# A change to a kernel

A Trainium2 kernel in Tile for eight cores. Each change is traced through the code before it is run; then its result is given, and at the end why.

## The inputs

From the reference program:

~~~python
D_MODEL = 1024
BATCH = 1
SEQ = 256
DEPTH = 2
GRID_W = 64
N_MEM = 256
HEAD_DIM = 64
NORM_EPS = 1e-6
MEM_HEADS = 4
MEM_DIM = MEM_HEADS * HEAD_DIM
MIX_DIM = D_MODEL - MEM_DIM
NA_HEADS = MIX_DIM // HEAD_DIM
NA_WIN_H = 8
NA_WIN_W = 16
NA_QBLK_W = 16
NA_KBLK_W = NA_QBLK_W + NA_WIN_W
NA_IN = 3 * MIX_DIM + MEM_DIM
GLA_HEADS = 4
GLA_DK = MIX_DIM // 2 // GLA_HEADS
GLA_DV = MIX_DIM // GLA_HEADS
GLA_GATE_RANK = 16
GLA_TAU = 16.0
GLA_CHUNK = 64
GLA_IN = 2 * GLA_HEADS * GLA_DK + 2 * MIX_DIM + 2 * GLA_GATE_RANK + MEM_DIM
N_GROUPS = 4
EXPERTS_PER_GROUP = 8
N_EXPERTS = N_GROUPS * EXPERTS_PER_GROUP
TOP_K = 2
EXPERT_FF = 512
MOE_BLOCK = 256
N_NA_LAYERS = (DEPTH + 1) // 2
N_GLA_LAYERS = DEPTH // 2
kernel_name = "hybrid_na_gla_hmoe_encoder"
_drawn_inputs = setup_float32
def setup_float32(seed: int = 0) -> dict:
    key = jax.random.key(0)
    ks = jax.random.split(key, 21)
    nrm = lambda k, shape, s: jax.random.normal(k, shape, jnp.float32) * s
    D = D_MODEL
    return {
        "x": nrm(ks[0], (BATCH, SEQ, D), 1.0),
        "mem": nrm(ks[1], (BATCH, N_MEM, D), 1.0),
        "mem_norm": 1.0 + nrm(ks[2], (D,), 0.02),
        "final_norm": 1.0 + nrm(ks[3], (D,), 0.02),
        "norm_mix": 1.0 + nrm(ks[4], (DEPTH, D), 0.02),
        "norm_ffn": 1.0 + nrm(ks[5], (DEPTH, D), 0.02),
        "w_mem_kv": nrm(ks[6], (DEPTH, D, 2 * MEM_DIM), D ** -0.5),
        "w_out": nrm(ks[7], (DEPTH, D, D), D ** -0.5),
        "na_w_in": nrm(ks[8], (N_NA_LAYERS, D, NA_IN), D ** -0.5),
        "na_rpb": nrm(ks[9], (N_NA_LAYERS, NA_HEADS, 2 * NA_WIN_H - 1, 2 * NA_WIN_W - 1), 0.1),
        "gla_w_in": nrm(ks[10], (N_GLA_LAYERS, D, GLA_IN), D ** -0.5),
        "gla_gate_up": nrm(ks[11], (N_GLA_LAYERS, 2, GLA_GATE_RANK, GLA_HEADS * GLA_DK), GLA_GATE_RANK ** -0.5),
        "gla_gate_bias": nrm(ks[12], (N_GLA_LAYERS, 2, GLA_HEADS * GLA_DK), 0.1),
        "gla_out_norm": 1.0 + nrm(ks[13], (N_GLA_LAYERS, GLA_DV), 0.02),
        "moe_w_group": nrm(ks[14], (DEPTH, D, N_GROUPS), D ** -0.5),
        "moe_b_group": nrm(ks[15], (DEPTH, N_GROUPS), 0.01),
        "moe_w_router": nrm(ks[16], (DEPTH, D, N_EXPERTS), D ** -0.5),
        "moe_b_router": nrm(ks[17], (DEPTH, N_EXPERTS), 0.01),
        "moe_w1": nrm(ks[18], (DEPTH, N_EXPERTS, D, EXPERT_FF), D ** -0.5),
        "moe_w3": nrm(ks[19], (DEPTH, N_EXPERTS, D, EXPERT_FF), D ** -0.5),
        "moe_w2": nrm(ks[20], (DEPTH, N_EXPERTS, EXPERT_FF, D), EXPERT_FF ** -0.5),
    }
def setup_float32(seed=0):
    import zlib
    import numpy as np
    out = dict(_drawn_inputs(seed))
    spreads = {}
    factors = {'mem_norm': 8.0,
     'final_norm': 27.043,
     'moe_b_group': 29.672,
     'na_rpb': 4.206,
     'gla_gate_up': 4.6,
     'gla_gate_bias': 8.0,
     'gla_out_norm': 31.44,
     'moe_b_router': 8.0,
     'norm_ffn': 2.672}
    for name, (base, spread) in spreads.items():
        noise = np.random.default_rng([zlib.crc32(name.encode()), seed]).standard_normal(out[name].shape)
        drawn = base * np.exp(spread * noise) if base else spread * noise
        out[name] = __import__('jax').numpy.asarray(drawn.astype(out[name].dtype))
    for name, factor in factors.items():
        out[name] = (out[name] * factor).astype(out[name].dtype)
    return out
def setup_inputs():
    return {k: jnp.asarray(v).astype(jnp.bfloat16) for k, v in setup_float32(0).items()}
~~~

## The kernel

This version passes the check below. Parts that the changes do not touch are left out, as marked.

~~~python
import numpy as np
from concourse import mybir
import concourse.bass as bass
A8 = ("core_a", "core_b", "hbm")
BF, F32, F16 = mybir.dt.bfloat16, mybir.dt.float32, mybir.dt.float16
AF = mybir.ActivationFunctionType
OP = mybir.AluOpType
X = mybir.AxisListType.X
G8 = [list(range(8))]
EPS = 1e-6
NEG = -30000.0
def input_shard_spec():
    return {
        "moe_w1": (None, A8, None, None),
        "moe_w3": (None, A8, None, None),
        "moe_w2": (None, A8, None, None),
        "w_out": (None, None, A8),
        "moe_w_group": (None, A8, None),
        "moe_w_router": (None, A8, None),
    }
def _consts():
    i = np.arange(128)
# ... lines 23 to 27 left out
    maskrev = np.concatenate([m[::-1], m[::-1]], 0)
    U = (i[:, None] < i[None, :]).astype(np.float32)
    iota = np.tile(np.arange(32, dtype=np.float32)[None, :] - 64.0, (128, 1))
    blk = (i[:, None] // 32 == np.arange(4)[None, :]).astype(np.float32)
    after = (c[None, :] >= i[:, None] % 64).astype(np.float32)
    before = (c[None, :] <= i[:, None] % 64).astype(np.float32)
    a = np.concatenate([ident, maskrev, ident[::-1]], 1)
    b = np.concatenate([U, iota, blk, after, before], 1)
    import ml_dtypes
    return a.astype(ml_dtypes.bfloat16), b.astype(ml_dtypes.bfloat16)
def kernel(tc, ins, outs):
    with tc.manual_schedule():
        _program(tc, ins, outs)
def _program(tc, ins, outs):
    nc = tc.nc
    V, S, P, T, SY = nc.vector, nc.scalar, nc.gpsimd, nc.tensor, nc.sync
    ET = mybir.EngineType
    ENGINES = [ET.PE, ET.Activation, ET.DVE, ET.SP, ET.Pool]
    SYNC = mybir.DependencyInfo(mybir.DependencyClass.Sync, mybir.DependencyReason.DATA)
    ca, cb = _consts()
    dca = nc.inline_tensor(ca, name="cst_a")
    dcb = nc.inline_tensor(cb, name="cst_b")
    with (
        tc.tile_pool(name="sb", bufs=1) as sb,
        tc.tile_pool(name="wt", bufs=4) as wt,
        tc.tile_pool(name="ps", bufs=8, space=bass.MemoryType.PSUM) as pp,
    ):
        def t(shape, dt, name, tag=None):
            return sb.tile(shape, dt, name=name, tag=tag or name)
        def ps(shape, dt, name):
            return pp.tile(shape, dt, name=name, tag="ps")
        wz = t([128, 512], BF, "wz")
        V.memset(wz[:], 0.0)
        def warm(n):
            w = ps([128, 512], F32, "w")
            for _ in range(n):
                T.matmul(w[:], wz[:, 0:128], wz[:], start=True, stop=True)
        xm = t([128, 2, 2, 1024], BF, "xm")
        x, mem = xm[:, 0], xm[:, 1]
        CA = t([128, 448], BF, "CA")
        CB = t([128, 292], BF, "CB")
        grow = t([40, 128], BF, "grow")
        xv = ins["x"][0].rearrange("(i p) d -> p i d", p=128)
        mv_ = ins["mem"][0].rearrange("(i p) d -> p i d", p=128)
        SY.dma_start(out=x[:, 0], in_=xv[:, 0])
        S.dma_start(out=CA[:, 0:320], in_=dca[:, :])
        S.preload_act_table_set("natural_log_exp_and_others")
        SY.dma_start(out=x[:, 1], in_=xv[:, 1])
        SY.dma_start(out=mem, in_=mv_)
        P.dma_start(out=grow[0:16, :], in_=ins["norm_mix"][:].rearrange("l (k p) -> (l k) p", p=128))
        P.dma_start(out=grow[16:32, :], in_=ins["norm_ffn"][:].rearrange("l (k p) -> (l k) p", p=128))
        P.dma_start(out=grow[32:40, :], in_=ins["mem_norm"][:].rearrange("(k p) -> k p", p=128))
        pid = SY.partition_id()
        pidv = V.partition_id()
        pidp = P.partition_id()
        pidt = T.partition_id()
        wq = t([128, 8, 128], BF, "wq")
        wkk = t([128, 8, 128], BF, "wkk")
        wv = t([128, 8, 128], BF, "wv")
        naw = ins["na_w_in"][0].rearrange("(k p) f -> p k f", p=128)
        mkw = ins["w_mem_kv"][:].rearrange("l (k p) f -> l p k f", p=128)
        hi6t = (pidt + 2) // 8
        mo = (pid % 2) * 128
        no = (pid % 6) * 128
        with tc.If(pid < 6) as cmp:
            SY.dma_start(out=wq[:], in_=naw[:, :, bass.ds(no, 128)])
            SY.dma_start(out=wkk[:], in_=naw[:, :, bass.ds(no + 768, 128)])
            SY.dma_start(out=wv[:], in_=naw[:, :, bass.ds(no + 1536, 128)])
        with cmp.Else():
            SY.dma_start(out=wq[:], in_=naw[:, :, bass.ds(mo + 2304, 128)])
            SY.dma_start(out=wkk[:], in_=mkw[0][:, :, bass.ds(mo, 128)])
            SY.dma_start(out=wv[:], in_=mkw[0][:, :, bass.ds(mo + 256, 128)])
        rb = t([128, 2, 256], BF, "rb")
        h0 = (pid % 6) * 2
        rp = ins["na_rpb"][:].flatten()
        for u in range(2):
            win_ = rp[bass.ds(h0 * 465 + (4 + u) * 31 - 48, 800)]
            win_ = bass.AP(win_.tensor, win_.offset, [[1, 64], [465, 2], [1, 256]])
            SY.dma_start(out=rb[64 * u:64 * u + 64], in_=win_)
        SY.dma_start(out=CB[:], in_=dcb[:, :])
        wo0 = t([128, 8, 128], BF, "wo0")
        SY.dma_start(out=wo0[:], in_=ins["w_out"][0].rearrange("(k p) f -> p k f", p=128))
        wrt = t([128, 2, 36], BF, "wrt")
        P.dma_start(out=wrt[:, :, 0:4], in_=ins["moe_w_group"][:].rearrange("l p f -> p l f"))
        P.dma_start(out=wrt[:, :, 4:36], in_=ins["moe_w_router"][:].rearrange("l p f -> p l f"))
        hdp = pidp // 2
        rbias = t([128, 2, 12], BF, "rbias")
        P.dma_start(out=rbias[:, :, 0:4], in_=ins["moe_b_group"][:].unsqueeze(0).to_broadcast([128, 2, 4]))
        P.dma_start(out=rbias[:, :, 4:12], in_=ins["moe_b_router"][:, bass.ds(hdp * 8, 8)].unsqueeze(0).to_broadcast([128, 2, 8]))
        ident = CA[:, 0:128]
        mask = CA[:, 128:192]
        Um = CB[:, 0:128]
        iota = CB[:, 128:160]
        blk = CB[:, 160:164]
        after, before = CB[:, 164:228], CB[:, 228:292]
        onesb = t([128, 128], BF, "onesb")
        MU = t([128, 2, 256], BF, "MU")
        W1, W3, W2 = {}, {}, {}
        flight = []
        DEPTH = 4
        def wload(dst, src, after=None):
            d = SY.dma_start(out=dst, in_=src)
            if after is not None:
                tc.add_manual_dep(d.ins, after.ins.name, SYNC, reason="load behind the exchange")
            if len(flight) >= DEPTH:
                tc.add_manual_dep(d.ins, flight[-DEPTH].name, SYNC, reason="bounded weight loads in flight")
            flight.append(d.ins)
        def load_experts(l, after=None):
            for nm, D in (("w1", W1), ("w3", W3)):
                for e in range(4):
                    D[l, e] = wt.tile([128, 8, 512], BF, name=nm)
                for h in range(4):
                    for e in range(4):
                        wsrc = ins["moe_" + nm][l, e].rearrange("(k p) f -> p k f", p=128)
                        wload(D[l, e][:, 2 * h:2 * h + 2], wsrc[:, 2 * h:2 * h + 2], after)
                        after = None
            for e in range(4):
                W2[l, e] = wt.tile([128, 4, 1024], BF, name="w2")
            for f0, f1, c0, c1 in ((0, 2, 0, 512), (2, 4, 0, 512), (0, 4, 512, 768), (0, 4, 768, 1024)):
                for e in range(4):
                    wsrc = ins["moe_w2"][l, e].rearrange("(k p) f -> p k f", p=128)
                    wload(W2[l, e][:, f0:f1, c0:c1], wsrc[:, f0:f1, c0:c1])
        load_experts(0)
        wl = t([128, 8, 640], BF, "wl")
        glw = ins["gla_w_in"][0].rearrange("(k p) f -> p k f", p=128)
        hd = pid // 2
        wmk = t([128, 8, 96], BF, "wmk", "wq")
        wload(wl[:, :, 0:96], glw[:, :, bass.ds(hd * 96, 96)])
        wload(wmk[:, :, 0:64], mkw[1][:, :, bass.ds(hd * 64, 64)])
        wload(wl[:, :, 96:192], glw[:, :, bass.ds(hd * 96 + 384, 96)])
        wload(wmk[:, :, 64:96], mkw[1][:, :, bass.ds(pid * 32 + 256, 32)])
        wload(wl[:, :, 544:608], glw[:, :, bass.ds(hd * 64 + 2336, 64)])
        wload(wl[:, :, 608:640], glw[:, :, 2304:2336])
        wo1 = t([128, 8, 128], BF, "wo1", "wo0")
        w1o = ins["w_out"][1]
        def load_mixer_kv(after):
            wload(wl[:, :, 192:448], glw[:, :, bass.ds(hd * 192 + 768, 256)], after)
            wload(wl[:, :, 448:544], glw[:, :, bass.ds(pid * 96 + 1536, 96)])
            wload(wo1[0:96, :, :], w1o[0:768, :].rearrange("(k p) f -> p k f", p=96))
            wload(wo1[96:128, :, :], w1o[768:1024, :].rearrange("(k p) f -> p k f", p=32))
        gub = t([64, 2, 96], BF, "gub")
        gu = t([64, 2, 96], F16, "gu")
        P.memset(gub[:], 0.0)
        pmx = [t([128, 10], BF, f"pmx{l}") for l in range(2)]
        for l in range(2):
            P.memset(pmx[l][:, 9:10], 0.0)
        for u in range(2):
            P.dma_start(out=gub[32 * u:32 * u + 16, 0, :], in_=ins["gla_gate_up"][0, 0, :, bass.ds(hdp * 96, 96)])
            P.dma_start(out=gub[32 * u + 16:32 * u + 32, 1, :], in_=ins["gla_gate_up"][0, 1, :, bass.ds(hdp * 96, 96)])
        gbb = t([1, 2, 96], BF, "gbb")
        P.dma_start(out=gbb[:], in_=ins["gla_gate_bias"][:, :, bass.ds(hdp * 96, 96)])
        onb = t([128, 96], BF, "onb")
        P.dma_start(out=onb[:], in_=ins["gla_out_norm"][:, bass.ds((pidp % 2) * 96, 96)].to_broadcast([128, 96]))
        P.memset(onesb[:], 1.0)
        P.memset(MU[:], 1.0)
        for ch in range(4):
            pu = slice(64 * (ch % 2), 64 * (ch % 2) + 64)
            P.tensor_copy(MU[pu, ch // 2, 64 * ch:64 * ch + 64], after[pu])
        fnb = t([128, 128], BF, "fnb")
        P.dma_start(out=fnb[:], in_=ins["final_norm"][bass.ds(pidp * 128, 128)].unsqueeze(0).to_broadcast([128, 128]))
        epst = t([128, 1], F32, "epst")
        V.memset(epst[:], EPS)
        onesf = t([128, 128], F32, "onesf")
        V.memset(onesf[:], 1.0)
        onesr = t([1, 256], BF, "onesr")
        V.memset(onesr[:], 1.0)
        V.memset(CA[:, 320:448], 0.0)
        identf = t([128, 128], F32, "identf")
        V.tensor_copy(identf[:], ident)
        warm(7)
        gT_ps = ps([128, 40], BF, "gT_ps")
        T.transpose(gT_ps[:], grow[:], ident[0:40, 0:40])
        gT = t([128, 40], F32, "gT")
        V.tensor_copy(gT[:], gT_ps[:])
        gmix0, gffn, gmem = gT[:, 0:8], (gT[:, 16:24], gT[:, 24:32]), gT[:, 32:40]
        hi6v = (pidv + 2) // 8
        junk = t([128, 1024], F32, "junk")
        junk2 = t([128, 256], F32, "junk2")
        ssq = t([128, 4], F32, "ssq")
        rs4 = t([128, 4], F32, "rs4")
        for i in range(2):
            S.activation(junk[:], x[:, i], AF.Square, accum_out=ssq[:, i:i + 1])
        XH = t([128, 2, 8, 256], F16, "XH")
        XL = t([128, 2, 8, 256], F16, "XL")
        def rsqrt(dst, src, n):
            S.activation(dst, src, AF.Ln, bias=epst[:], scale=1.0 / n)
            S.activation(dst, dst, AF.Exp, scale=-0.5)
        def hilo(k2, a, g, hi, lo):
            xp = ps([128, 2, 256], F32, "xp")
            for kk in range(2):
                k = 2 * k2 + kk
                for i in range(2):
                    T.matmul(xp[:, kk, 128 * i:128 * i + 128], a[:, i, 128 * k:128 * k + 128], ident, start=True, stop=True)
            for kk in range(2):
                k = 2 * k2 + kk
                S.activation(hi[:, k], xp[:, kk], AF.Copy, scale=g[:, k:k + 1])
            for kk in range(2):
                k = 2 * k2 + kk
                V.scalar_tensor_tensor(lo[:, k], xp[:, kk], g[:, k:k + 1], hi[:, k], OP.mult, OP.subtract)
        Js = t([128, 128], BF, "Js")
        V.tensor_copy(Js[:], CA[:, bass.ds(hi6v * 128 + 192, 128)])
        for k2 in range(4):
            hilo(k2, x, gmix0, XH[:, 0], XL[:, 0])
        for k2 in range(4):
            hilo(k2, mem, gmem, XH[:, 1], XL[:, 1])
        for i in range(2):
            S.activation(junk[:], mem[:, i], AF.Square, accum_out=ssq[:, 2 + i:3 + i])
        rsqrt(rs4[:], ssq[:], 1024)
        bias = t([128, 2, 2, 256], BF, "bias", "bias")
        for h in range(2):
            for qt in range(2):
                r0 = rb[:, h, 62 * (1 - qt):62 * (1 - qt) + 157]
                win = bass.AP(r0.tensor, r0.offset, [list(r0.ap[0]), [31, 4], [1, 64]])
                V.tensor_tensor(bias[:, h, qt].rearrange("p (a b) -> p a b", a=4), win,
                                mask.unsqueeze(1).to_broadcast([128, 4, 64]), OP.add)
        rsx, rsm = rs4[:, 0:2], rs4[:, 2:4]
        rss = t([128, 2], F32, "rss")
        V.tensor_copy(rss[:], rs4[:, bass.ds(hi6v * 2, 2)])
        def own(a, k, c0, c1):
            return a[:, bass.ds(hi6t, 1), k, c0:c1].rearrange("p a f -> p (a f)")
        q_ps = ps([128, 256], F32, "q_ps")
        for k in range(8):
            T.matmul(q_ps[:], wq[:, k], XH[:, 0, k], start=(k == 0), stop=False)
            T.matmul(q_ps[:], wq[:, k], XL[:, 0, k], start=False, stop=(k == 7))
        k_ps = ps([128, 256], F32, "k_ps")
        for k in range(8):
            T.matmul(k_ps[:], wkk[:, k], own(XH, k, 0, 256), start=(k == 0), stop=False)
            T.matmul(k_ps[:], wkk[:, k], own(XL, k, 0, 256), start=False, stop=(k == 7))
        v_ps = [ps([128, 128], F32, "v_ps") for i in range(2)]
        def v_proj(i):
            for k in range(8):
                T.matmul(v_ps[i][:], own(XH, k, 128 * i, 128 * i + 128), wv[:, k], start=(k == 0), stop=False)
                T.matmul(v_ps[i][:], own(XL, k, 128 * i, 128 * i + 128), wv[:, k], start=False, stop=(k == 7))
        v_proj(0)
        def bcrow(cols, name):
            p = ps([128, 256], F32, name + "_ps")
            for i in range(2):
                T.matmul(p[:, 128 * i:128 * i + 128], cols[:, i:i + 1].to_broadcast([128, 128]), identf[:], start=True, stop=True)
            return p
        bcs_ps = bcrow(rss[:], "bcs")
        bcx_ps = bcrow(rsx, "bcx")
        qT = t([128, 256], F32, "qT")
        kT = t([128, 256], F32, "kT")
        bcx = t([128, 256], F32, "bcx")
        bcs = t([128, 256], F32, "bcs")
        bcm = t([128, 256], F32, "bcm")
        v0 = t([128, 2, 128], F16, "v0")
        S.copy(bcs[:], bcs_ps[:])
        S.activation(bcx[:], bcx_ps[:], AF.Copy, scale=0.125)
        V.tensor_tensor(kT[:], k_ps[:], bcs[:], OP.mult)
        V.tensor_tensor(qT[:], q_ps[:], bcx[:], OP.mult)
        ident16 = t([128, 128], F16, "ident16")
        V.tensor_copy(ident16[:], ident)
        s_ps = [ps([128, 2, 256], F32, "s_ps") for h in range(2)]
        for h in range(2):
            hh = slice(64 * h, 64 * h + 64)
            for qt in range(2):
                T.matmul(s_ps[h][:, qt], qT[hh, 128 * qt:128 * qt + 128], kT[hh, :], start=True, stop=False)
                T.matmul(s_ps[h][:, qt], Js[:], bias[:, h, qt], start=False, stop=True)
        v_proj(1)
        nm = [t([128, 2], F32, f"nm{h}") for h in range(2)]
        sm = [t([128, 2], F32, f"sm{h}") for h in range(2)]
        pr_ = [t([128, 2, 256], F32, f"pr{h}") for h in range(2)]
        p16 = [t([128, 2, 256], F16, f"p16{h}") for h in range(2)]
        pt = [t([128, 2, 256], F16, f"pt{h}") for h in range(2)]
        for h in range(2):
            V.tensor_reduce(nm[h][:], s_ps[h][:], X, OP.max, negate=True)
        for h in range(2):
            for qt in range(2):
                S.activation(pr_[h][:, qt], s_ps[h][:, qt], AF.Exp, bias=nm[h][:, qt:qt + 1], accum_out=sm[h][:, qt:qt + 1])
            S.activation(v0[:, h], v_ps[h][:], AF.Copy, scale=rss[:, h:h + 1])
        def norm_transpose(h):
            V.reciprocal(sm[h][:], sm[h][:])
            for qt in range(2):
                V.tensor_scalar(p16[h][:, qt], pr_[h][:, qt], sm[h][:, qt:qt + 1], None, OP.mult)
            tp = [ps([128, 256], F16, "tp") for kt in range(2)]
            for kt in range(2):
                for qt in range(2):
                    T.transpose(tp[kt][:, 128 * qt:128 * qt + 128], p16[h][:, qt, 128 * kt:128 * kt + 128], ident16[:])
            S.copy(pt[h][:, 0], tp[0][:])
            V.tensor_copy(pt[h][:, 1], tp[1][:])
        o_ps = ps([128, 256], F32, "o_ps")
        def pv(h):
            hh = slice(64 * h, 64 * h + 64)
            for kt in range(2):
                T.matmul(o_ps[hh, :], v0[:, kt, hh], pt[h][:, kt], start=(kt == 0), stop=(kt == 1))
        norm_transpose(0)
        pv(0)
        norm_transpose(1)
        pv(1)
        att0 = t([128, 256], F16, "att0")
        S.copy(att0[:], o_ps[:])
        def allgather(dst, src, pat="R p f -> S p R f"):
            with tc.collective(replica_groups=G8, shared_outs=[dst[:]], sems=1) as cc:
                inc = cc.remote_dma_broadcast_einops(dst[:], src[:], remote_sem=cc.sems[0], repeat=pat)
                cc.wait_inc(cc.sems[0], inc, acquire=[dst[:]])
        def alltoall(dst, src, pat="R p S f -> S p R f"):
            with tc.collective(replica_groups=G8, shared_outs=[dst[:]], sems=1) as cc:
                inc = cc.remote_dma_broadcast_einops(dst[:], src[:], remote_sem=cc.sems[0], rearrange=pat)
                cc.wait_inc(cc.sems[0], inc, acquire=[dst[:]])
        att_all = t([128, 8, 256], F16, "att_all0", "XL")
        allgather(att_all, att0)
        xs = t([128, 2, 128], BF, "xs")
        V.tensor_copy(xs[:], x[:, :, bass.ds(pidv * 128, 128)])
        gslf = t([128, 4], F32, "gslf")
        V.tensor_copy(gslf[:, 0:1], gT[:, bass.ds(pidv + 16, 1)])
        V.tensor_copy(gslf[:, 1:2], gT[:, bass.ds(pidv + 24, 1)])
        V.tensor_copy(gslf[:, 2:3], gT[:, bass.ds(pidv + 8, 1)])
        gwr = t([128, 2, 36], F32, "gwr")
        for l in range(2):
            V.tensor_scalar(gwr[:, l], wrt[:, l], gslf[:, l:l + 1], None, OP.mult)
        def mixer_tail(l, att_all, wo, res, resT, yrecv, maps):
            pT = ps([128, 256], F32, "pT")
            pN = ps([128, 2, 128], F32, "pN")
            if l == 0:
                for i in range(2):
                    T.matmul(pT[:, 128 * i:128 * i + 128], xs[:, i], ident, start=(i == 0), stop=False, skip_group_check=True)
                T.matmul(pN[:].rearrange("p a b -> p (a b)"), ident, xs[:].rearrange("p a b -> p (a b)"), start=True, stop=False, skip_group_check=True)
            else:
                T.matmul(pT[:], identf[:], resT[:], start=True, stop=False, skip_group_check=True)
                T.matmul(pN[:].rearrange("p a b -> p (a b)"), identf[:], res[:].rearrange("p a b -> p (a b)"), start=True, stop=False, skip_group_check=True)
                for i in range(2):
                    for r in range(8):
                        T.matmul(pN[:, i], maps[:, r, 128 * i:128 * i + 128], yrecv[:, r], start=False, stop=False, skip_group_check=True)
            if l == 0:
                warm(6)
            for c in range(8):
                T.matmul(pT[:], wo[:, c], att_all[:, c], start=False, stop=(c == 7), skip_group_check=True)
            x1T = t([128, 256], F32, f"x1T{l}", "x1T0")
            sq = t([128, 256], F32, f"sq{l}", "Tsq")
            S.copy(x1T[:], pT[:])
            S.activation(sq[:], pT[:], AF.Square)
            for i in range(2):
                for c in range(8):
                    T.matmul(pN[:, i], att_all[:, c, 128 * i:128 * i + 128], wo[:, c], start=False, stop=(c == 7), skip_group_check=True)
                if i == 0:
                    lp = ps([128, 2, 37], F32, "lp")
                    for j in range(2):
                        T.matmul(lp[:, j, 1:37], x1T[:, 128 * j:128 * j + 128], gwr[:, l], start=True, stop=True)
                    for j in range(2):
                        T.matmul(lp[:, j, 0:1], sq[:, 128 * j:128 * j + 128], onesf[:, 0:1], start=True, stop=True)
                    pay = t([128, 8, 2, 13], F32, f"pay{l}", "Tpay")
                    V.tensor_copy(pay[:, :, :, 0:5].rearrange("p r j c -> p j r c"), lp[:, :, 0:5].unsqueeze(2).to_broadcast([128, 2, 8, 5]))
                    for j in range(2):
                        V.tensor_copy(pay[:, :, j, 5:13].rearrange("p (g u) e -> p g u e", u=2),
                                      lp[:, j, 5:37].rearrange("p (g e) -> p g e", g=4).unsqueeze(2).to_broadcast([128, 4, 2, 8]))
            x1 = t([128, 2, 128], F32, f"x1_{l}")
            x1h = t([128, 2, 128], F16, f"x1h{l}", "Tx1h")
            S.copy(x1h[:], pN[:])
            V.tensor_copy(x1[:], pN[:])
            pall = t([128, 8, 26], F32, f"pall{l}", "Tpall")
            xall = t([128, 8, 256], F16, f"xall{l}", "sh")
            with tc.collective(replica_groups=G8, shared_outs=[pall[:], xall[:]], sems=2) as cc:
                i0 = cc.remote_dma_broadcast_einops(pall[:], pay[:].rearrange("p r j c -> p r (j c)"), remote_sem=cc.sems[0], rearrange="R p S f -> S p R f")
                i1 = cc.remote_dma_broadcast_einops(xall[:], x1h[:].rearrange("p a b -> p (a b)"), remote_sem=cc.sems[1], repeat="R p f -> S p R f")
                cc.wait_inc(cc.sems[0], i0, acquire=[pall[:]])
                cc.wait_inc(cc.sems[1], i1, acquire=[xall[:]])
            return x1, x1h, x1T, pall, xall
        def route(l, pall):
            lg = t([128, 2, 13], F32, f"lg{l}", "Tlg")
            pv4 = pall[:].rearrange("p r (i c) -> p i c r", i=2)
            rst = t([128, 2], F32, f"rst{l}", "Trst")
            V.tensor_reduce(lg[:, :, 0], pv4[:, :, 0], X, OP.add)
            rsqrt(rst[:], lg[:, :, 0], 1024)
            V.tensor_reduce(lg[:, :, 1:13], pv4[:, :, 1:13], X, OP.add)
            L = t([128, 2, 12], F32, f"L{l}", "TL")
            for i in range(2):
                V.scalar_tensor_tensor(L[:, i], lg[:, i, 1:13], rst[:, i:i + 1], rbias[:, l], OP.mult, OP.add)
            gl, el = L[:, :, 0:4], L[:, :, 4:12]
            gmx = t([128, 2], F32, f"gmx{l}", "Tgmx")
            V.tensor_reduce(gmx[:], gl, X, OP.max)
            m8 = t([128, 2, 8], F32, f"m8{l}", "Tm8")
            for i in range(2):
                V.max(m8[:, i], el[:, i])
            sel = t([128, 2], F32, f"sel{l}", "Tsel")
            V.tensor_tensor(sel[:].unsqueeze(2), L[:, :, bass.ds(pidv // 2, 1)], gmx[:].unsqueeze(2), OP.is_ge)
            msk = t([128, 2, 8], F32, f"msk{l}", "Tmsk")
            ex = t([128, 2, 12], F32, f"ex{l}", "Tex")
            mk = t([128, 2, 4], BF, f"mk{l}", "Tmk")
            for i in range(2):
                V.scalar_tensor_tensor(mk[:, i], L[:, i, bass.ds((pidv % 2) * 4 + 4, 4)], m8[:, i, 1:2], sel[:, i:i + 1].to_broadcast([128, 4]), OP.is_ge, OP.mult)
            pos = ps([128, 3, 4], F32, "pos")
            T.matmul(pos[:, 0], Um, mk[:, 0], start=True, stop=True)
            T.matmul(pos[:, 1], Um, mk[:, 1], start=True, stop=False)
            T.matmul(pos[:, 1], onesb, mk[:, 0], start=False, stop=True)
            T.matmul(pos[:, 2], onesb, mk[:, 0], start=True, stop=False)
            T.matmul(pos[:, 2], onesb, mk[:, 1], start=False, stop=True)
            V.tensor_tensor(ex[:, :, 0:8], el, m8[:, :, 0:1].to_broadcast([128, 2, 8]), OP.subtract)
            V.tensor_tensor(ex[:, :, 8:12], gl, gmx[:].unsqueeze(2).to_broadcast([128, 2, 4]), OP.subtract)
            S.activation(ex[:], ex[:], AF.Exp)
            S.preload_act_table(AF.Silu)
            pm = pmx[l][:, 0:8].rearrange("p (i e) -> p i e", i=2)
            V.scalar_tensor_tensor(pm, mk[:], -64.0, pos[:, 0:2], OP.mult, OP.add)
            V.tensor_reduce(pmx[l][:, 8:9], pos[:, 2], X, OP.max)
            mall = t([128, 8, 10], BF, f"mall{l}", "Tmall")
            allgather(mall, pmx[l])
            Sx = t([128, 2, 128], F16, f"Sx{l}", "TSx")
            for i in range(2):
                V.tensor_tensor(Sx[:, i].rearrange("p (e s) -> p e s", e=4), pm[:, i].unsqueeze(2).to_broadcast([128, 4, 32]),
                                iota.unsqueeze(1).to_broadcast([128, 4, 32]), OP.is_equal)
            V.tensor_tensor(msk[:], el, m8[:, :, 1:2].to_broadcast([128, 2, 8]), OP.is_ge)
            V.tensor_tensor(ex[:, :, 0:8], ex[:, :, 0:8], msk[:], OP.mult)
            den = t([128, 2, 2], F32, f"den{l}", "Tden")
            V.tensor_reduce(den[:, :, 0], ex[:, :, 0:8], X, OP.add)
            V.tensor_reduce(den[:, :, 1], ex[:, :, 8:12], X, OP.add)
            tot = t([128, 2], F32, f"tot{l}", "Ttot")
            V.tensor_tensor(tot[:], den[:, :, 0], den[:, :, 1], OP.mult)
            V.reciprocal(tot[:], tot[:])
            rg = t([128, 2, 5], F16, f"rg{l}", "Trg")
            V.tensor_copy(rg[:, :, 0], rst[:])
            V.tensor_tensor(rg[:, :, 1:5], ex[:, :, bass.ds((pidv % 2) * 4, 4)], tot[:].unsqueeze(2).to_broadcast([128, 2, 4]), OP.mult)
            pf = t([128, 2, 4], F32, f"pf{l}", "Tpf")
            V.scalar_tensor_tensor(pf[:], mk[:], -512.0, pos[:, 0:2], OP.mult, OP.add)
            return Sx, rg, mall, pf
        def experts(l, Sx, rg, mall, pf, xall, behind, extra):
# ... lines 443 to 455 left out
            def up(W):
                dst = ps([128, 512], F32, "h")
                for k in range(8):
                    for e in range(4):
                        es = slice(32 * e, 32 * e + 32)
                        T.matmul(dst[es, :], xg[:, k, es], W[l, e][:, k], start=(k == 0), stop=(k == 7), tile_position=(0, 32 * e))
                return dst
            def gather():
                gp = [ps([128, 4, 128], F32, "gp") for _ in range(2)]
# ... lines 465 to 475 left out
            def hidden(between=lambda: None):
# ... lines 477 to 480 left out
                for hh in range(2):
                    ap_ = ps([128, 2, 128], F16, "ap_")
                    c0 = slice(256 * hh, 256 * hh + 256)
                    V.scalar_tensor_tensor(a2[:, c0], h3[:, c0], sv[:, 0:1], a1[:, c0], OP.mult, OP.mult)
                    for f in (2 * hh, 2 * hh + 1):
# ... lines 486 to 488 left out
            def down(yy, c0, c1):
                n, o = c0 // 512, c0 % 512
                for f in range(4):
                    for e in range(4):
                        es = slice(32 * e, 32 * e + 32)
                        T.matmul(yy[n][es, o:o + c1 - c0], aT[:, f, es], W2[l, e][:, f, c0:c1], start=(f == 0), stop=(f == 3), tile_position=(0, 32 * e), skip_group_check=True)
            def gated(dst, yy, c0, c1):
                n, o = c0 // 512, c0 % 512
                return V.tensor_scalar(dst[:, c0:c1], yy[n][:, o:o + c1 - c0], sv[:, 1:2], None, OP.mult)
            reg = []
            def read_counts():
                V.tensor_reduce(cg[:], mall[:, :, 8], X, OP.max)
                reg.append(nc.values_load(cg[0:1, 0:1], engines=ENGINES, min_val=0, max_val=256,
                                          skip_runtime_bounds_check_because="a count of the 256 tokens"))
                for i in range(2):
                    V.tensor_tensor(Sall[:, i].rearrange("p r (e s) -> p r e s", e=4), mall[:, :, 4 * i:4 * i + 4].unsqueeze(3).to_broadcast([128, 8, 4, 32]),
                                    iota.unsqueeze(1).unsqueeze(1).to_broadcast([128, 8, 4, 32]), OP.is_equal)
# ... lines 506 to 521 left out
            yrecv = t([128, 8, 128], F16, f"yrecv{l}", "XL")
            with tc.collective(replica_groups=G8, shared_outs=[yrecv[:]], sems=1) as cc:
                inc = cc.remote_dma_broadcast_einops(yrecv[:], ysb[:].rearrange("p (s f) -> p s f", s=8), remote_sem=cc.sems[0], rearrange="R p S f -> S p R f")
                cc.wait_inc(cc.sems[0], inc, acquire=[yrecv[:]])
            prm = t([128, 2, 4], F32, f"prm{l}", "Tprm")
            with tc.If(over > 32, preferred_fallthrough_block=False):
                V.memset(ysend[:], 0.0)
                V.tensor_scalar(prm[:], pf[:], 1.0, 448.0, OP.mult, OP.add)
                with tc.For_i(32, over, 32):
                    V.tensor_scalar(prm[:], prm[:], 1.0, -32.0, OP.mult, OP.add)
                    for i in range(2):
# ... lines 533 to 540 left out
                    for n in range(2):
                        nn = slice(512 * n, 512 * n + 512)
                        down(yy, 512 * n, 512 * n + 512)
                        gated(ysx, yy, 512 * n, 512 * n + 512)
# ... lines 545 to 553 left out
        def sum_natural(yx):
            p = ps([128, 2, 128], F32, "xn")
            for r in range(8):
                T.matmul(p[:].rearrange("p a b -> p (a b)"), ident16[:], yx[:, r].rearrange("p a b -> p (a b)"), start=(r == 0), stop=(r == 7))
            return p
        def extra0(yx):
            p = sum_natural(yx)
            V.tensor_tensor(x1[:], x1[:], p[:], OP.add)
            p = ps([128, 2, 128], F32, "xt")
            for i in range(2):
                for r in range(8):
                    T.matmul(p[:, i], yx[:, r, i], ident16[:], start=(r == 0), stop=(r == 7))
            V.tensor_tensor(x1T[:], x1T[:], p[:].rearrange("p a b -> p (a b)"), OP.add)
        def extra1(yx):
            p = sum_natural(yx)
            V.tensor_tensor(x3h[:], x3h[:], p[:], OP.add)
        x1, _, x1T, pall, xall = mixer_tail(0, att_all, wo0, None, None, None, None)
        warm(12)
        rt = route(0, pall)
# ... lines 573 to 584 left out
        for i in range(2):
            o = slice(128 * i, 128 * i + 128)
            S.activation(sq2[:, o], yT[i][:], AF.Square)
            gate = V.tensor_scalar(pay2[:].bitcast(F16)[:, o], yT[i][:], gslf[:, 2:3], None, OP.mult)
# ... lines 589 to 596 left out
        hall = t([128, 8, 130], F32, "hall", "sh")
        allgather(hall, pay2)
        bcm_ps = bcrow(rsm, "bcm")
        S.copy(bcm[0:64], bcm_ps[0:64])
# ... lines 601 to 632 left out
        def projT(p, cols, m, k0=0, k1=8):
            for k in range(k0, k1):
                T.matmul(p[0:m], wl[:, k, cols:cols + m], hT[k], start=(k == 0), stop=(k == 7))
# ... lines 636 to 652 left out
        C = t([96, 514], F32, "C")
# ... lines 654 to 674 left out
        def cview(off, dims):
            a = C[:]
            return bass.AP(a.tensor, a.offset + off, [list(a.ap[0])] + [list(z) for z in dims])
        def c4(ap):
            return ap.rearrange("p (a b) -> p a b", b=64)
        nref = t([96, 2, 3], F32, "nref")
        D = t([96, 2, 256], F32, "D", "Tbig2")
        DK = t([96, 2, 192], F32, "DK", "Tbig3")
        EQ = t([96, 2, 256], F32, "EQ", "junk")
        EK = t([96, 2, 256], F32, "EK", "xl")
# ... lines 685 to 690 left out
        at = ps([128, 2, 256], F32, "at")
        db = ps([128, 2, 64], F32, "db")
        so_, sq_, sc_ = {}, {}, {}
        for J in range(3):
            so_[0, J] = (0, 192, 320)[J]
            sq_[0, J] = slice(64 * (J + 1), 256)
            sc_[0, J] = slice(1 + 64 * (J + 1), 257)
            so_[1, J] = (0, 64, 192)[J]
            sq_[1, J] = slice(0, 64 * (J + 1))
            sc_[1, J] = slice(257, 257 + 64 * (J + 1))
        def stv(d, J):
            w = sq_[d, J].stop - sq_[d, J].start
            return st[:, d, so_[d, J]:so_[d, J] + w]
        def half(ch):
            return slice(64 * (ch % 2), 64 * (ch % 2) + 64)
        def scan(d):
            base = 1 + 256 * d
            if d == 0:
                V.tensor_tensor_scan(C[:, 1:257], az[:, 0], mz[:, 0], 0.0, OP.add, OP.subtract)
            else:
                V.tensor_tensor_scan(C[:, 258:514], mz[:, 1], az[:, 1], 0.0, OP.add, OP.subtract)
            V.tensor_scalar(nref[:, d], cview(64 + 257 * d, [[64, 3]]), 1.0 / 16, None, OP.mult)
            V.tensor_tensor(c4(D[:, d]), cview(base, [[64, 4], [1, 64]]), cview(32 + 257 * d, [[64, 4], [0, 64]]), OP.subtract)
            V.tensor_tensor(c4(DK[:, d]), cview(1 + 320 * d, [[64, 3], [1, 64]]), cview(64 + 257 * d, [[64, 3], [0, 64]]), OP.subtract)
        def decay(d):
            for J in range(3):
                S.activation(stv(d, J), C[:, sc_[d, J]], AF.Exp, bias=nref[:, d, J:J + 1], scale=-1.0 / 16)
            S.activation(DK[:, d], DK[:, d], AF.Exp, scale=1.0 / 16)
            S.activation(EK[:, d], D[:, d], AF.Exp, scale=1.0 / 16)
            S.activation(EQ[:, d], D[:, d], AF.Exp, scale=-1.0 / 16)
        def keys(d):
            (P if d == 0 else V).tensor_tensor(DK[:, d], DK[:, d], k1[:, 0:192] if d == 0 else k1[:, 64:256], OP.mult)
            P.tensor_tensor(EK[:, d], EK[:, d], k1[:], OP.mult)
        def queries(d):
            for J in range(3):
                V.tensor_tensor(stv(d, J), stv(d, J), q1[:, sq_[d, J]], OP.mult)
            if d == 1:
                keys(1)
            (P if d == 0 else V).tensor_tensor(EQ[:, d], EQ[:, d], q1[:], OP.mult)
        def scores(d):
            for J in range(3):
                T.matmul(at[half(J + d), (J + d) // 2, sq_[d, J]], DK[:, d, 64 * J:64 * J + 64], stv(d, J), start=True, stop=True)
            for ch in range(4):
                c0 = slice(64 * ch, 64 * ch + 64)
                dst = at[half(ch), ch // 2, c0] if d == 0 else db[half(ch), ch // 2, :]
                T.matmul(dst, EK[:, d, c0], EQ[:, d, c0], start=True, stop=True)
        scan(0)
        decay(0)
        V.tensor_scalar(mqT[:], mq_ps[0:64], 0.125, None, OP.mult)
        V.tensor_copy(k1[:], gk_ps[0:96])
        keys(0)
        scan(1)
        decay(1)
        queries(0)
        for qt in range(2):
            T.matmul(ms_ps[:, qt], mqT[:, 128 * qt:128 * qt + 128], mkT[:], start=True, stop=True)
        scores(0)
        queries(1)
        for i in range(2):
            S.activation(v1[:, i], gv_ps[:, i], AF.Copy, scale=rs1[:, i:i + 1])
        for i in range(2):
            V.tensor_scalar(eg[:, i], gg_ps[:, i], nrs[:, i:i + 1], 80.0, OP.mult, OP.min)
        V.tensor_reduce(nm1[:], ms_ps[:], X, OP.max, negate=True)
        V.tensor_tensor(nm1[:], nm1[:], rs1[:], OP.mult)
        scores(1)
        S.activation(eg[:], eg[:], AF.Exp)
        S.activation(eg[:], eg[:], AF.Ln, bias=1.0)
        S.activation(eg[:], eg[:], AF.Exp, scale=-1.0)
        for qt in range(2):
            S.activation(pr_[0][:, qt], ms_ps[:, qt], AF.Exp, bias=nm1[:, qt:qt + 1], scale=rs1[:, qt:qt + 1], accum_out=sm1[:, qt:qt + 1])
        P.tensor_tensor(eg[:], eg[:], onb[:].unsqueeze(1).to_broadcast([128, 2, 96]), OP.mult)
        AT = t([128, 2, 256], F16, "AT", "bias")
        tb = t([128, 2, 64], F16, "tb")
        for jt in range(2):
            V.scalar_tensor_tensor(AT[:, jt], at[:, jt], rs1[:, jt:jt + 1], MU[:, jt], OP.mult, OP.mult)
        for jt in range(2):
            V.scalar_tensor_tensor(tb[:, jt], db[:, jt], rs1[:, jt:jt + 1], before, OP.mult, OP.mult)
        for i in range(2):
            V.scalar_tensor_tensor(gg[:, i], gg_ps[:, i], rsq[:, i:i + 1], eg[:, i], OP.mult, OP.mult)
        V.reciprocal(sm1[:], sm1[:])
        for qt in range(2):
            V.tensor_scalar(p16[0][:, qt], pr_[0][:, qt], sm1[:, qt:qt + 1], None, OP.mult)
        go_ps = [ps([128, 192], F32, "go_ps") for i in range(2)]
        for i in range(2):
            for jt in range(2):
                T.matmul(go_ps[i][:], AT[:, jt, 128 * i:128 * i + 128], v1[:, jt], start=(jt == 0), stop=False, skip_group_check=True)
            for u in range(2):
                pu = slice(64 * u, 64 * u + 64)
                T.matmul(go_ps[i][pu, :], tb[pu, i], v1[pu, i], start=False, stop=(u == 1), skip_group_check=True)
        tp = ps([128, 2, 256], F16, "tp")
        for kt in range(2):
            for qt in range(2):
                T.transpose(tp[:, kt, 128 * qt:128 * qt + 128], p16[0][:, qt, 128 * kt:128 * kt + 128], ident16[:])
        so = t([128, 2], F32, "so")
        for i in range(2):
            S.activation(junk2[:, 0:192], go_ps[i][:], AF.Square, scale=rs1[:, i:i + 1], accum_out=so[:, i:i + 1])
        ro = t([128, 2], F32, "ro")
        rsqrt(ro[:], so[:], 192)
        V.tensor_copy(pt[0][:], tp[:])
        mo_ps = ps([128, 256], F32, "mo_ps")
        for kt in range(2):
            T.matmul(mo_ps[96:128], mv[:, kt], pt[0][:, kt], start=(kt == 0), stop=(kt == 1), tile_position=(0, 96))
        mx = t([128, 2, 96], F16, "mx")
        for i in range(2):
            V.scalar_tensor_tensor(mx[:, i], go_ps[i][:, bass.ds((pidv % 2) * 96, 96)], ro[:, i:i + 1], gg[:, i], OP.mult, OP.mult)
        att1 = t([128, 256], F16, "att1", "att0")
        mt_ps = ps([128, 256], F16, "mt_ps")
        for i in range(2):
            T.transpose(mt_ps[0:96, 128 * i:128 * i + 128], mx[:, i], ident16[:])
        S.copy(att1[96:128], mo_ps[96:128])
        V.tensor_copy(att1[0:96], mt_ps[0:96])
        att_all = t([128, 8, 256], F16, "att_all1", "xm")
        allgather(att_all, att1)
        _, x3h, _, pall, xall = mixer_tail(1, att_all, wo1, x1, x2T, yrecv, maps)
        warm(12)
        rt = route(1, pall)
        yrecv, maps = experts(1, *rt, xall, lambda last: None, extra1)
        yn = [ps([128, 128], F32, "yn") for i in range(2)]
        for i in range(2):
            T.matmul(yn[i][:], ident16[:], x3h[:, i], start=True, stop=False)
        pay4 = [t([128, 65], F32, f"pay4{i}", ("Tpay", "pay41")[i]) for i in range(2)]
        for i in range(2):
            for r in range(8):
                T.matmul(yn[i][:], maps[:, r, 128 * i:128 * i + 128], yrecv[:, r], start=False, stop=(r == 7))
            S.activation(junk2[:, 128 * i:128 * i + 128], yn[i][:], AF.Square, accum_out=pay4[i][:, 64:65])
            V.tensor_tensor(pay4[i][:, 0:64].bitcast(F16), yn[i][:], fnb[:], OP.mult)
        fall = [t([128, 8, 65], F32, f"fall{i}", ("sh", "C")[i]) for i in range(2)]
        with tc.collective(replica_groups=G8, shared_outs=[fall[0][:], fall[1][:]], sems=2) as cc:
            inc = [cc.remote_dma_broadcast_einops(fall[i][:], pay4[i][:], remote_sem=cc.sems[i], repeat="R p f -> S p R f") for i in range(2)]
            for i in range(2):
                cc.wait_inc(cc.sems[i], inc[i], acquire=[fall[i][:]])
        s4 = t([128, 2], F32, "s4")
        r4 = t([128, 2], F32, "r4")
        ob = t([128, 2, 1024], BF, "ob", "xl")
        for i in range(2):
            V.tensor_reduce(s4[:, i:i + 1], fall[i][:][:, :, 64], X, OP.add)
            rsqrt(r4[:, i:i + 1], s4[:, i:i + 1], 1024)
        def scaled(eng, i, c0, c1):
            dst = ob[:, i, 128 * c0:128 * c1].rearrange("p (r c) -> p r c", c=128)
            src = fall[i][:].bitcast(F16)[:, c0:c1, 0:128]
            if eng is S:
                S.activation(dst, src, AF.Copy, scale=r4[:, i:i + 1])
            else:
                eng.tensor_scalar(dst, src, r4[:, i:i + 1], None, OP.mult)
        def store(eng, i, c0, c1):
            eng.dma_start(out=outs[0][0, 128 * i:128 * i + 128, 128 * c0:128 * c1], in_=ob[:, i, 128 * c0:128 * c1])
        scaled(V, 0, 0, 4)
        store(SY, 0, 0, 4)
        scaled(V, 0, 4, 8)
        store(SY, 0, 4, 8)
        scaled(S, 1, 6, 8)
        scaled(V, 1, 0, 4)
        store(SY, 1, 0, 4)
        scaled(V, 1, 4, 6)
        store(S, 1, 4, 8)
~~~

## The check

Each version is built for the chip and then run in the instruction-level simulator with its race detector on. The run must end, and the outputs must be finite and agree with the reference within bounds. A version can fail by a data race, a semaphore race, a deadlock, NaN or inf, wrong values, a read of memory that it has not written, or a refusal by the build. The simulator fills memory that was never written with NaN and refuses most reads of bytes that still belong to an earlier tile. Tile gives a tile its slot at its first write; tiles of one tag take their slots in the order in which the code first writes them, while other ready work may be reordered; a deadlock over slots is found when the kernel is built.

## Change 1, to the kernel above

~~~diff
--- before.py
+++ after.py
@@ -106,7 +106,7 @@
             SY.dma_start(out=rb[64 * u:64 * u + 64], in_=win_)
         SY.dma_start(out=CB[:], in_=dcb[:, :])
         wo0 = t([128, 8, 128], BF, "wo0")
-        SY.dma_start(out=wo0[:], in_=ins["w_out"][0].rearrange("(k p) f -> p k f", p=128))
+        SY.dma_start(out=wo0[:], in_=ins["w_out"][0].rearrange("(p k) f -> p k f", k=8))
         wrt = t([128, 2, 36], BF, "wrt")
         P.dma_start(out=wrt[:, :, 0:4], in_=ins["moe_w_group"][:].rearrange("l p f -> p l f"))
         P.dma_start(out=wrt[:, :, 4:36], in_=ins["moe_w_router"][:].rearrange("l p f -> p l f"))
@@ -163,8 +163,8 @@
         def load_mixer_kv(after):
             wload(wl[:, :, 192:448], glw[:, :, bass.ds(hd * 192 + 768, 256)], after)
             wload(wl[:, :, 448:544], glw[:, :, bass.ds(pid * 96 + 1536, 96)])
-            wload(wo1[0:96, :, :], w1o[0:768, :].rearrange("(k p) f -> p k f", p=96))
-            wload(wo1[96:128, :, :], w1o[768:1024, :].rearrange("(k p) f -> p k f", p=32))
+            wload(wo1[:].rearrange("(c q) k f -> c q k f", c=8)[:, 0:12], w1o[0:768, :].rearrange("(c q k) f -> c q k f", c=8, k=8))
+            wload(wo1[:].rearrange("(c q) k f -> c q k f", c=8)[:, 12:16], w1o[768:1024, :].rearrange("(c q k) f -> c q k f", c=8, k=8))
         gub = t([64, 2, 96], BF, "gub")
         gu = t([64, 2, 96], F16, "gu")
         P.memset(gub[:], 0.0)
@@ -317,16 +317,16 @@
         pv(1)
         att0 = t([128, 256], F16, "att0")
         S.copy(att0[:], o_ps[:])
-        def allgather(dst, src, pat="R p f -> S p R f"):
+        def allgather(dst, src, pat="R p f -> S p R f", sizes=None):
             with tc.collective(replica_groups=G8, shared_outs=[dst[:]], sems=1) as cc:
-                inc = cc.remote_dma_broadcast_einops(dst[:], src[:], remote_sem=cc.sems[0], repeat=pat)
+                inc = cc.remote_dma_broadcast_einops(dst[:], src[:], remote_sem=cc.sems[0], repeat=pat, sizes=sizes)
                 cc.wait_inc(cc.sems[0], inc, acquire=[dst[:]])
         def alltoall(dst, src, pat="R p S f -> S p R f"):
             with tc.collective(replica_groups=G8, shared_outs=[dst[:]], sems=1) as cc:
                 inc = cc.remote_dma_broadcast_einops(dst[:], src[:], remote_sem=cc.sems[0], rearrange=pat)
                 cc.wait_inc(cc.sems[0], inc, acquire=[dst[:]])
         att_all = t([128, 8, 256], F16, "att_all0", "XL")
-        allgather(att_all, att0)
+        allgather(att_all, att0, "R (q k) f -> S (R q) k f", {"k": 8})
         xs = t([128, 2, 128], BF, "xs")
         V.tensor_copy(xs[:], x[:, :, bass.ds(pidv * 128, 128)])
         gslf = t([128, 4], F32, "gslf")
@@ -800,7 +800,7 @@
         S.copy(att1[96:128], mo_ps[96:128])
         V.tensor_copy(att1[0:96], mt_ps[0:96])
         att_all = t([128, 8, 256], F16, "att_all1", "xm")
-        allgather(att_all, att1)
+        allgather(att_all, att1, "R (q k) f -> S (R q) k f", {"k": 8})
         _, x3h, _, pall, xall = mixer_tail(1, att_all, wo1, x1, x2T, yrecv, maps)
         warm(12)
         rt = route(1, pall)
~~~

### Trace

1. The hunks, in order.
 - (a) The `wo0` load changes its DRAM view from `(k p) f` to `(p k) f`, k=8. The tile [128, 8, 128] BF, its tag and its queue stay.
 - (b) The two `wo1` loads keep 768 and 256 rows but change both sides. The SBUF side becomes `"(c q) k f -> c q k f"`, sliced `[:, 0:12]` and `[:, 12:16]`; the tag is still "wo0".
 - (c) `allgather` gains `sizes=None`, handed to `remote_dma_broadcast_einops`.
 - (d) The layer 0 gather into `att_all0` (tag "XL") uses `"R (q k) f -> S (R q) k f"`, k=8.
 - (e) The layer 1 gather into `att_all1` (tag "xm") uses the same pattern. No semaphore, PSUM bank or tile size changes.

2. Layer 0 index match. The consumer is `T.matmul(pT[:], wo[:, c], att_all[:, c], ...)`, summing over partition and c. It needs `wo[p, c]` and `att_all[p, c]` to name the same feature.
 - New weight: `wo0[p, k] = w_out[8p + k]`.
 - New gather as written: sender R, source partition 8q+k, goes to partition 16R+q, slot k. With 128 = 16*8, q runs 0..15.
 - R=0, q=0, k=0: partition 0, slot 0, feature 0; weight row 0.
 - R=3, q=5, k=2: source partition 42, feature 3*128+42 = 426; destination partition 53, weight row 8*53+2 = 426.
 - R=7, q=15, k=7: feature 1023; partition 127, row 1023.
 The pattern and the weight agree. The same `att_all` and `wo` feed `pN`, so both products hold.

3. Layer 1 index match. `att1[0:96]` holds feature 96R+p; `att1[96:128]` holds 768+32R+(p-96).
 - First load: the source `(c q k)` with c=8, k=8 has q=12, so the row is 96c+8q+k.
 - Second load: 256/64 = 4 values of q, row 768+32c+8q'+k, at slice q = 12+q'.
 - R=0, p=0: partition 0, slot 0, row 0.
 - R=4, p=50: q=6, k=2, partition 70, slot 2; row 384+48+2 = 434, and 96*4+50 = 434.
 - R=7, p=127: q=15, k=7, partition 127; row 768+224+24+7 = 1023.
 The intended algebra is right, so what remains is how the accesses are addressed.

4. The `wo0` destination is `wo0[:]`, with partitions in dim 0 only. The source row for p is eight 256-byte rows in sequence, 2048 bytes contiguous. No partition step occurs in a later dim, so this load is legal and `wo0` is fully written.

5. Does the `wo1` destination keep its partitions in dim 0? One partition's row of `wo1` is 8*128 = 1024 elements, 2048 bytes. The view `wo1[:].rearrange("(c q) k f -> c q k f", c=8)[:, 0:12]` has dims c (step 16 rows, count 8), q (step one row, count 12), then k, f contiguous. c and q cannot be merged back into one partition dim. The second view has the same form with count 4. So q is a non-leading dim stepping whole partitions.
 The Trainium skill's DMA page says such an SBUF-side pattern builds and runs but mis-addresses: the partition comes from dim 0 alone, and later steps run inside that partition's row. Its exemption is for a destination walked through a DGE shape register; `wload` prints only `SY.dma_start(out=dst, in_=src)`, with no such request.

6. Following that rule by hand for the first load:
 - c=0, q=0: partition 0, bytes 0..2047 of the tile, as intended.
 - c=0, q=1: partition 0, bytes 2048..4095 from the tile's start, past its end; partition 1 was intended.
 - c=0, q=11: partition 0, bytes 22528..24575.
 - c=4, q=6: partition 64, 12288 bytes in, instead of partition 70.
 - c=7, q=11: partition 112, instead of partition 123.
 The second load starts at partition 16c+12 and runs up to three rows past the end there. Of 128 partitions, only 16c and 16c+12 get `wo1` bytes: 16 partitions. The other 112 receive nothing, while bytes of neighbouring allocations are overwritten.

7. Who else could write those 112 partitions under the name `wo1`? Only `load_mixer_kv` writes the tile; the previous code covered 0:96 and 96:128. Its slot belonged to `wo0` through `t([128, 8, 128], BF, "wo1", "wo0")`. So `mixer_tail(1, ...)`, reading `wo[:, c]` on all 128 partitions, meets bytes left by the earlier tile. The check refuses that read.

8. The gather source deserves the same question. `att0` is [128, 256] F16; `(q k)` steps eight partitions for q and one for k, so a single pattern over q, k, f would again step partitions in a non-leading dim. Whether `remote_dma_broadcast_einops` emits that pattern or cuts it into pieces is not printed, and nor is its acceptance of `sizes`. The destination `(R q)` is contiguous, 16R..16R+15, with k in the free dim, so that side is sound. Source partition 53 would be q=6, k=5; in one uncut pattern it would be read at partition 48, 2560 bytes on. This is a possible earlier failure, or a refusal, but not certain.

9. Ordering and slots. `cc.wait_inc(cc.sems[0], inc, acquire=[dst[:]])` is untouched, and the increment comes from the same call. Other users, `allgather(mall, ...)` and `allgather(hall, ...)`, pass `sizes=None`; whether that equals the omitted argument rests on the builder. The `wload` chain keeps the same number of loads, so `flight[-DEPTH]` names the same positions. No tag order changes, so no slot cycle arises.

10. Could the build refuse the `wo1` load first? Both sides hold 8*12*8*128 elements, then 8*4*8*128; the merged patterns are short. The cited rule says this form builds. An additional builder check stays possible.

11. Weighing. The algebra in steps 2 and 3 is exact, so a simulator resolving partition steps flatly would pass the version. Against that stands the stated rule: the `wo1` loads fill 16 of 128 partitions and spill past the tile, and layer 1 then reads what was not written. A build refusal and a race on the spilled bytes rank below it. The forecast is a read of unwritten or stale tile bytes, with real uncertainty over how the simulator treats the pattern.

Verdict before the run: it reads memory that it has not written, or goes out of bounds (chance of passing: 38 in 100).

### Result

The version read memory that it had not written, or went out of bounds.

~~~text
concourse.bass_interp.WorkerFailure: Worker process crashed during simulation: 1 (exit code 1), 2 (exit code 1), 3 (exit code 1), 4 (exit code 1), 5 (exit code 1), 6 (exit code 1), 7 (exit code 1), 8 (exit code 1)
Worker 1 raised ValueError: wo1_219: access pattern [[16384, 8], [1, 12288]] at element offset 0, with 2-byte elements, spans bytes [0, 24576) of each partition, counted from the tensor's first byte there, but the tensor's bytes there are [0, 2048). On trn2 a run past the end does not wrap into the next partition: it lands on whatever is allocated after the tensor in the same one. Keep the access inside the tensor, or allocate one tensor that covers the whole range
(The other workers' errors are in this exception's `raised`, and on stderr.)
~~~

## Trying a fix

Steps 5 and 6 found it: in `[[16384, 8], [1, 12288]]` the 16384 is c's 16 rows, the 12288 q's 12 rows of 1024 elements, hence 24576 bytes against `wo1`'s 2048. A repair needs partitions in dim 0 alone; the second `wo1` load shares the slip.

~~~diff
--- before.py
+++ after.py
@@ -164,6 +164,7 @@
             wload(wl[:, :, 192:448], glw[:, :, bass.ds(hd * 192 + 768, 256)], after)
             wload(wl[:, :, 448:544], glw[:, :, bass.ds(pid * 96 + 1536, 96)])
-            wload(wo1[:].rearrange("(c q) k f -> c q k f", c=8)[:, 0:12], w1o[0:768, :].rearrange("(c q k) f -> c q k f", c=8, k=8))
-            wload(wo1[:].rearrange("(c q) k f -> c q k f", c=8)[:, 12:16], w1o[768:1024, :].rearrange("(c q k) f -> c q k f", c=8, k=8))
+            for c in range(8):
+                wload(wo1[16 * c:16 * c + 12], w1o[96 * c:96 * c + 96, :].rearrange("(q k) f -> q k f", k=8))
+                wload(wo1[16 * c + 12:16 * c + 16], w1o[768 + 32 * c:800 + 32 * c, :].rearrange("(q k) f -> q k f", k=8))
         gub = t([64, 2, 96], BF, "gub")
         gu = t([64, 2, 96], F16, "gu")
~~~

Each load now covers 12 or 4 consecutive partitions inside the 2048-byte row, and the sixteen loads fill all 128 partitions with the rows of step 3. The `flight` chain grows by fourteen loads but stays on one queue. The remaining risk is step 8's gather source: `wo1` reuses the slot of `wo0`, whose readers need the layer 0 gather, so that gather likely ran without refusal, though its values are unproven. Chance of passing: 77 in 100.

The patched version passed the check.

The run confirms that the sixteen `wo1` loads, each stepping partitions in dim 0 alone, and both regrouped gathers give outputs within bounds; the patched version was not run on a chip. The patch cures the fault and adds no order beyond the `flight` chain. It gives up two wide loads for sixteen of 12 or 4 partitions. No run tested the `[:, 12:16]` load alone, and the passing run shows no other place to mend.

## Why change 1 failed

The deciding rule is on the Trainium skill's DMA page: an SBUF-side operand takes its partitions from dim 0 alone, and a run past its row stays in the same partition. Before the change the loads wrote `wo1[0:96, :, :]` and `wo1[96:128, :, :]`, with the regrouping on the DRAM side only. A chip would be harmed: the page's measurement puts such data in unrelated SBUF bytes, and 112 partitions of `wo1` would stay unloaded (on a chip: not run).

The trace in hindsight. The forecast was right in its class. Steps 5 and 6 decided it.

Step 7 is false in "The check refuses that read": the load itself was refused for running out of bounds, before any `mixer_tail(1, ...)` read. Step 11 repeats this in its forecast of "a read of unwritten or stale tile bytes".

Step 11's doubt over flat partition steps is settled: the simulator bounds the run inside the partition. Step 10's refusal by the build did not come first; the error arose in simulation. Step 8 left open how an unprinted builder treats the gather source and `sizes`. The patched version keeps both gathers as the change wrote them and passes, so neither fails the check.

To carry over. When a rearrange splits the partition dim of an SBUF-side DMA operand, check whether a non-leading dim steps whole partitions. If so, multiply the later row steps out in bytes and compare them with one partition's row.
